# A change to a kernel

A Trainium2 kernel in raw Bass. Each change is traced through the code before it is run; then its result is given, and at the end why.

## The inputs

From the reference program:

~~~python
D_MODEL = 2048
BATCH = 1
SEQ = 256
DEPTH = 2
DEC_BATCH = 8
DEC_SEQ = 1
PAST_LEN = 2048
PAGE_SIZE = 128
N_EVEN = (DEPTH + 1) // 2
N_ODD = DEPTH // 2
HEAD_DIM = 128
H_A = D_MODEL // (2 * HEAD_DIM)
DK_A = HEAD_DIM
DV_A = HEAD_DIM
H_B = D_MODEL // (2 * HEAD_DIM)
DH_B = HEAD_DIM
MOBA_BLOCK = 256
MOBA_TOPK = 3
MOBA_QCHUNK = 16
ROT_DIM = DH_B // 4
ROPE_THETA = 500000.0
H_C = 8
DK_C = D_MODEL // H_C
DV_C = D_MODEL // H_C
RET_THETA = 10000.0
SCAN_CHUNK = 64
D_FF = 256 * ((8 * D_MODEL // 3 + 255) // 256)
CONV_W = 3
EPS = 1e-6
A_W = H_A * DK_A
B_W = H_B * DH_B
EVEN_IN = 4 * A_W + 3 * B_W
ODD_IN = 2 * H_C * DK_C + 2 * H_C * DV_C
PAGES_PER_BLOCK = MOBA_BLOCK // PAGE_SIZE
kernel_name = 'hgrn2_moba_retention_convffn_step'
_drawn_inputs = setup_inputs
def setup_inputs(seed: int = 0) -> dict:
    key = jax.random.key(seed)
    ks = jax.random.split(key, 24)
    f32 = jnp.float32
    n_pages = PAST_LEN // PAGE_SIZE
    used = DEC_BATCH * n_pages
    n_pool = used + max(1, used // 4)
    def nrm(k, shape, s):
        return jax.random.normal(k, shape, f32) * s
    perm = jax.random.permutation(ks[0], n_pool)
    page_table = perm[:used].reshape(DEC_BATCH, n_pages).astype(jnp.int32)
    return {
        'x_prompt': nrm(ks[1], (BATCH, SEQ, D_MODEL), 1.0),
        'x_sample': nrm(ks[2], (DEC_BATCH, DEC_SEQ, D_MODEL), 1.0),
        'cache_k': nrm(ks[3], (N_EVEN, n_pool, PAGE_SIZE, H_B, DH_B), 1.0),
        'cache_v': nrm(ks[4], (N_EVEN, n_pool, PAGE_SIZE, H_B, DH_B), 1.0),
        'page_table': page_table,
        'state_hgrn': nrm(ks[5], (N_EVEN, DEC_BATCH, H_A, DK_A, DV_A), 0.5),
        'state_ret': nrm(ks[6], (N_ODD, DEC_BATCH, H_C, DK_C, DV_C), 1.0),
        'state_conv': nrm(ks[7], (DEPTH, DEC_BATCH, CONV_W - 1, D_FF), 1.0),
        'norm_mix': 1.0 + nrm(ks[8], (DEPTH, D_MODEL), 0.05),
        'norm_ffn': 1.0 + nrm(ks[9], (DEPTH, D_MODEL), 0.05),
        'norm_final': 1.0 + nrm(ks[10], (D_MODEL,), 0.05),
        'w_in_even': nrm(ks[11], (N_EVEN, D_MODEL, EVEN_IN), D_MODEL ** -0.5),
        'w_out_even': nrm(ks[12], (N_EVEN, A_W + B_W, D_MODEL), (A_W + B_W) ** -0.5),
        'gn_hgrn': 1.0 + nrm(ks[13], (N_EVEN, A_W), 0.05),
        'lb_hgrn': nrm(ks[14], (N_EVEN, A_W), 0.5),
        'w_in_odd': nrm(ks[15], (N_ODD, D_MODEL, ODD_IN), D_MODEL ** -0.5),
        'w_out_odd': nrm(ks[16], (N_ODD, H_C * DV_C, D_MODEL), (H_C * DV_C) ** -0.5),
        'gn_ret': 1.0 + nrm(ks[17], (N_ODD, H_C * DV_C), 0.05),
        'w_ffn_in': nrm(ks[18], (DEPTH, D_MODEL, 2 * D_FF), D_MODEL ** -0.5),
        'conv_w': nrm(ks[19], (DEPTH, CONV_W, D_FF), CONV_W ** -0.5),
        'conv_b': nrm(ks[20], (DEPTH, D_FF), 0.01),
        'w_ffn_out': nrm(ks[21], (DEPTH, D_FF, D_MODEL), D_FF ** -0.5),
    }
def setup_inputs(seed=0):
    import zlib
    import numpy as np
    out = dict(_drawn_inputs(seed))
    spreads = {}
    factors = {'conv_b': 7.269}
    for name, (base, spread) in spreads.items():
        noise = np.random.default_rng([zlib.crc32(name.encode()), seed]).standard_normal(out[name].shape)
        drawn = base * np.exp(spread * noise) if base else spread * noise
        out[name] = jnp.asarray(drawn.astype(out[name].dtype))
    for name, factor in factors.items():
        out[name] = (out[name] * factor).astype(out[name].dtype)
    return out
~~~

## The kernel

This version passes the check below. Parts that the changes do not touch are left out, as marked.

~~~python
from contextlib import ExitStack
import numpy as np
import concourse.bass as bass
from concourse import mybir
F32 = mybir.dt.float32
F32R = mybir.dt.float32r
I32 = mybir.dt.int32
ALU = mybir.AluOpType
ACT = mybir.ActivationFunctionType
AX_X = mybir.AxisListType.X
P = 128
SEQ, DEC = 256, 8
TOK = SEQ + DEC
D_MODEL, D_FF = 2048, 5632
MT = D_MODEL // P
FT = D_FF // P
HEADS = 8
PAGES = 16
PAGE = 128
BLOCKS = 8
TOPK = 3
CHUNK = 64
NCH = SEQ // CHUNK
LEVELS = 6
EPS = 1e-6
RK = 256
SLOTS = 8
UNIT = 4 * P
BIG = 1e30
# ... lines 30 to 35 stand in the diff
V_GNH = 5 * MT
V_GNR = V_GNH + HEADS
V_CONV = V_GNR + 2 * HEADS
V_ALL = V_CONV + 2 * 4 * FT
Z_QB, Z_KB, Z_VB, Z_QA, Z_FA, Z_IA, Z_GA = (HEADS * n for n in range(7))
ZE = 7 * HEADS
Z_Q, Z_K, Z_V, Z_G = range(0, 8, 2)
ZH = 8
ZO = ZH * HEADS
class Steps:
    def __init__(self, sem, names):
        self.sem, self.names, self.K = sem, list(names), len(names)
        self.index = {n: k + 1 for k, n in enumerate(self.names)}
        assert len(self.index) == self.K
        self.next = 0
    def start(self, engine):
        engine.sem_inc(self.sem, 1)
    def one(self, name):
        assert self.names[self.next % self.K] == name, (self.names[self.next % self.K], name)
        self.next += 1
        return 1
# ... lines 57 to 60 left out
class Phase:
    def __init__(self, kind, weights, first, tiles, ktu, src, t0):
        self.kind, self.w, self.first, self.n, self.ktu, self.src, self.t0 = kind, weights, first, tiles, ktu, src, t0
        self.u0 = 4 * t0
    def end(self):
        return self.t0 + self.n
def hybrid_step(nc, x_in, vecs, conv_state, w_even_in, w_even_out, w_odd_in, w_odd_out, w_f0_in, w_f0_o0, w_f0_o1,
                w_f0_o2, w_f1_in, w_f1_o0, w_f1_o1, w_f1_o2, cache_k, cache_v, page_table, state_hgrn, state_ret,
                c_ident, c_eye8, c_eye4, c_pairs, c_eye, c_blk, c_causal, c_rope_b, c_perm, c_rope_c, c_decay, c_sdec, c_gamma,
                c_level, c_reset, y_out, kT_out, vT_out, hgrn_p_out, hgrn_s_out, ret_p_out, ret_s_out, conv_out):
    ctx = ExitStack()
    with ctx:
        def sb(name, shape, dt=F32, stack=ctx):
            return stack.enter_context(nc.sbuf_tensor(name, shape, dt))
        def sem(name):
            return ctx.enter_context(nc.semaphore(name))
        with ExitStack() as part:
            EL = sb("EL", [P, LEVELS, SEQ], F32, part)
            Sst = sb("Sst", [P, NCH, P], F32, part)
            rows8 = sb("rows8", [P, 8, P], F32, part)
            S0 = sb("S0", [P, DEC, P], F32, part)
        vm8, om = rows8[0:8, :, :], rows8[32:40, :, :].rearrange("p b e -> p (b e)")
        raw = sb("raw", [P, SLOTS, UNIT])
# ... lines 84 to 89 stand in the diff
            sm = sb("sm", [P, 384], F32, part)
            pT = sb("pT", [P, 384], F32, part)
            vtok = sb("vtok", [P, 2, P], F32, part)
            blk = sb("blk", [P, 2 * P], F32, part)
            mx2 = sb("mx2", [P, 2], F32, part)
            nmx = sb("nmx", [P, 2], F32, part)
            lsum = sb("lsum", [P, 2], F32, part)
            rl = sb("rl", [P, 2], F32, part)
        with ExitStack() as part:
            G = sb("G", [P, DEC, BLOCKS, HEADS], F32, part)
            cmp = sb("cmp", [P, DEC, BLOCKS, HEADS], F32, part)
            rank = sb("rank", [P, DEC, BLOCKS, HEADS], F32, part)
        sb("ring_space", [P, 2 * SLOTS, UNIT])
        x = sb("x", [P, MT, TOK])
        hA = (sb("hA_hi", [P, MT, TOK], F32R), sb("hA_lo", [P, MT, TOK], F32R))
        vec = sb("vec", [P, V_ALL])
        with ExitStack() as part:
            v_spare0 = sb("v_spare0", [P, HEADS * P], F32, part)
        rstd = sb("rstd", [P, TOK])
        acc = sb("acc", [P, TOK])
        sq = sb("sq", [P, TOK])
# ... lines 111 to 114 left out
        with ExitStack() as part:
            def se(name, shape, dt=F32):
                return sb(name, shape, dt, part)
# ... lines 118 to 120 left out
            with ExitStack() as sub:
# ... lines 122 to 140 left out
            with ExitStack() as sub:
# ... lines 142 to 145 left out
            with ExitStack() as sub:
# ... lines 147 to 173 left out
        with ExitStack() as part:
            def so(name, shape, dt=F32):
                return sb(name, shape, dt, part)
# ... lines 177 to 200 left out
        with ExitStack() as part:
            def sf(name, shape, dt=F32):
                return sb(name, shape, dt, part)
# ... lines 204 to 213 left out
        st = [ctx.enter_context(nc.psum_tensor(f"stream{n}", [P, 512], F32)) for n in range(2)]
        m = [ctx.enter_context(nc.psum_tensor(f"mix{n}", [P, 512], F32)) for n in range(6)]
        phases = []
        def add(kind, w, first, tiles, ktu, src):
            phases.append(Phase(kind, w, first, tiles, ktu, src, phases[-1].end() if phases else 0))
            return phases[-1]
        E_IN = add("z_even", w_even_in, 0, ZE, 4, hA)
        E_OUT = add("out_norm_hB", w_even_out, 0, MT, 4, hA)
        def ffn(w_in, w_o, last):
            a = [add("ffn_hid1", w_in, 0, 2 * CHUNKS[0], 4, hB),
# ... lines 224 to 227 left out
                 add(last, w_o[2], 0, MT, 3, hid1)]
# ... lines 229 to 242 left out
        raw_landed = [sem(f"raw_landed{n}") for n in range(SLOTS // 2)]
        hi_done, lo_done, unit_used, tile_free = sem("hi_done"), sem("lo_done"), sem("unit_used"), sem("tile_free")
# ... lines 245 to 303 left out
        def col(t):
            return vec[:, bass.ds(t, 1)]
# ... lines 306 to 311 left out
        def _(sp):
# ... lines 313 to 315 left out
            def hgrn_states():
                sp.wait_ge(lo_done, 4 * ZE)
# ... lines 318 to 337 left out
            def load_pair(p, i):
                for half in range(4):
                    n = p.ktu * P
                    row = i * 2 + (p.first + half // 2)
                    if not (isinstance(i, int) and p is phases[0] and i == 0):
                        row = row if isinstance(i, int) else sp.snap(row)
                        sp.wait_ge(lo_done, i * 8 + (p.u0 + 2 * half + 2 - SLOTS))
                        if p is E_OUT and isinstance(i, int):
                            raw_released(half)
                    src = p.w[bass.ds(row, 1), half % 2, :, :].rearrange("o p (s n) -> p (o s) n", s=2)
                    sp.dma_start(raw[:, 2 * half:2 * half + 2, 0:n], src).then_inc(raw_landed[half], 16)
            for p in phases:
                peeled = p is E_IN or p is E_OUT
                if p is E_OUT:
                    hgrn_states()
                if peeled:
                    load_pair(p, 0)
                with sp.Fori(1 if peeled else 0, p.n // 2) as i:
                    load_pair(p, i)
            for c in range(4):
                sp.wait_ge(y_ready, 4 * c + 4)
                sp.dma_start(y_out[:, 4 * c:4 * c + 4, :], x[:, 4 * c:4 * c + 4, :]).then_inc(y_stored, 16)
            sp.wait_ge(y_stored, 64)
        @block.tensor
        def _(pe):
# ... lines 363 to 369 stand in the diff
                for k in range(4):
                    pe.wait_ge(lo_done, 8 * i + (p.u0 + 4 * j + k + 1))
                    for q in range(p.ktu):
                        kt, c = k * p.ktu + q, slice(q * P, (q + 1) * P)
                        hi, lo = whi[:, 4 * j + k, c], wlo[:, 4 * j + k, c]
                        first, last = kt == 0, kt == 4 * p.ktu - 1
                        if p is E_IN and isinstance(i, int) and i == 0 and j == 0:
# ... lines 377 to 382 stand in the diff
                    ins.then_inc(unit_used, 1)
            def stream(p, a, b):
                with pe.Fori(a, b) as i:
                    for j in range(2):
                        stream_tile(p, i, j)
            def norm_sum(n):
                if n < 4:
                    pe.wait_ge(NV.sem, NV.before(MT * n))
                    pe.wait_ge(NA.sem, NA.before(MT * n))
                else:
                    pe.wait_ge(XV.sem, XV.before(MT))
                mm(m[5][:, 0:TOK], ones[:, :], acc[:, :], start=True, stop=True).then_inc(norm_summed, 1)
            def stream_under_norm(p, n):
                pe.wait_ge(NV.sem, NV.before(MT * n - 1))
                pe.wait_ge(NA.sem, NA.before(MT * n - 1))
                stream_tile(p, 0, 0, last_k=n)
                norm_sum(n)
                stream_tile(p, 0, 1)
                stream(p, 1, p.n // 2)
            def rope(first, turn0):
                for half in range(2):
                    for t in range(4):
# ... lines 405 to 407 left out
                        mm(m[t][0:32, 0:TOK], perm[:, :], ze[0:32, first + 4 * half + t, :], start=True, stop=True).then_inc(RP, 1)
            def attention_scores(h):
# ... lines 410 to 412 left out
                mm(st[1][:, 0:P], q_[:, 0:P], k_[:, 0:P], start=True, stop=False, skip_group_check=True)
                mm(st[1][:, P:384], q_[:, P:SEQ], k_[:, 0:SEQ], start=False, stop=True, skip_group_check=True)\
# ... lines 415 to 426 left out
            def attention_out(h):
                pe.wait_ge(BA.sem, BA.at("pT", h))
                mm(st[1][:, 0:SEQ], vtok[:, 0, :], pT[:, 0:SEQ], start=True, stop=False, skip_group_check=True)
                mm(st[1][:, P:SEQ], vtok[:, 1, :], pT[:, SEQ:384], start=False, stop=True, skip_group_check=True)\
                    .then_inc(BP.sem, BP.one("o"))
            def value_pages(b, first, last):
                if first == 0:
# ... lines 434 to 436 left out
                for g in range(first, last):
                    n = PAGES * b + g
                    pe.wait_ge(v_landed[n % VSLOTS], 16 * (n // VSLOTS + 1))
                    for j in range(4):
                        ins = mm(st[0][32 * j:32 * j + 8, 0:2 * P], Pb[:, g * HEADS:(g + 1) * HEADS], v_slot(n)[:, j * 2 * P:(j + 1) * 2 * P],
                                 start=(g == 0), stop=(g == PAGES - 1), tile_position=(0, 32 * j))
                    ins.then_inc(v_used, 1)
            def value_columns(b):
# ... lines 445 to 447 left out
                for h in range(HEADS):
                    ins = mm(m[5][:, SEQ + h:SEQ + h + 1], om[:, h * P:(h + 1) * P], ones[32:40, 0:1], start=(h == 0), stop=(h == HEADS - 1),
                             skip_group_check=True)
                ins.then_inc(o8_ready, 1)
            def hgrn_head(h):
# ... lines 453 to 466 left out
                for c, banks in enumerate(((0, 1), (3, 4))):
                    for l in range(LEVELS + 1):
                        s = slice(c * P, (c + 1) * P)
                        k_, q_ = (EL[:, l, s], QE[:, l, s]) if l < LEVELS else (ka[par][:, s], ze[:, Z_QA + h, s])
                        ins = mm(m[banks[l // 4]][:, (l % 4) * P:(l % 4 + 1) * P], k_, q_, start=(l % 4 == 0),
# ... lines 472 to 477 left out
                for c in range(NCH):
                    r = slice((c % 2) * CHUNK, (c % 2 + 1) * CHUNK)
                    ins = mm(m[4 - c % 2][:, (c // 2) * P:(c // 2 + 1) * P], hk[r, c // 2, :], hv[r, c // 2, :], start=(c < 2),
                             stop=(c >= NCH - 2), skip_group_check=True)
                ins.then_inc(HP.sem, HP.one("U"))
                for k, w in enumerate("ab"):
                    mm(m[1 + k][:, :], kv8[:, 0:P], vm8[:, 4 * k:4 * k + 4, :], start=True, stop=True)\
# ... lines 485 to 488 left out
                for c in range(2):
                    mm(m[5][:, c * P:(c + 1) * P], hv[:, c, :], Aatt[:, c, :], start=(c == 0), stop=False, skip_group_check=True)
                for c in range(1, NCH):
                    ins = mm(m[5][:, c * CHUNK:(c + 1) * CHUNK], Sst[:, c - 1, :], qdec[:, c * CHUNK:(c + 1) * CHUNK],
# ... lines 493 to 496 left out
                for b in range(DEC):
                    ins = mm(m[3][0:8, 0:P], qm[:, b, :], S0[:, b, :], start=(b == 0), stop=(b == DEC - 1))
# ... lines 499 to 501 left out
                mm(m[4][:, 0:8], so8[:, :], ident[0:8, 0:8], start=True, stop=True).then_inc(HP.sem, HP.one("so_turned"))
                value_pages(h, 12, 16)
                pe.wait_ge(HA.sem, HA.at("square", h))
                mm(m[0][:, 0:TOK], ones[:, :], t1[:, :], start=True, stop=True).then_inc(HP.sem, HP.one("ssum"))
                attention_out(h)
                value_columns(h)
            def retention_stage(h, par, stage):
# ... lines 509 to 516 left out
                elif stage == 1:
                    pe.wait_ge(QV.sem, QV.at("kx2", h))
                    for d in range(2):
                        mm(m[0][:, 0:SEQ], kr[:, d, 0:P], qr[:, d, 0:SEQ], start=(d == 0), stop=False, skip_group_check=True)
                    for d in range(2):
                        ins = mm(m[0][:, SEQ:384], kr[:, d, P:SEQ], qr[:, d, P:SEQ], start=False, stop=(d == 1), skip_group_check=True)
# ... lines 523 to 532 left out
                elif stage == 2:
                    pe.wait_ge(QV.sem, QV.at("att", h))
                    pe.wait_ge(QA.sem, QA.at("v_rows", h))
                    for e in range(2):
                        mm(m[3][:, e * SEQ:(e + 1) * SEQ], rv[:, 0, e * P:(e + 1) * P], aT[:, 0:SEQ], start=(e == 0),
                           stop=False, skip_group_check=True)
                        ins = mm(m[3][:, e * SEQ + P:(e + 1) * SEQ], rv[:, 1, e * P:(e + 1) * P], aT[:, SEQ:384], start=False,
# ... lines 540 to 542 left out
                    for d in range(2):
                        for s in range(2):
                            ins = mm(m[4][:, d * RK:(d + 1) * RK], rk_[:, s, d * P:(d + 1) * P], rv[:, s, :],
# ... lines 546 to 557 left out
                elif stage == 5:
                    pe.wait_ge(QA.sem, QA.at("ro3", h))
                    for e in range(2):
                        ins = mm(m[0][:, e * 8:(e + 1) * 8], ro4[:, e * P:(e + 1) * P], eye4[:, :], start=(e == 0), stop=(e == 1),
# ... lines 562 to 564 left out
                    for e in range(2):
                        ins = mm(m[1][:, 0:TOK], ones[:, :], roT[:, e, :], start=(e == 0), stop=(e == 1))
                    ins.then_inc(QP.sem, QP.one("ssum"))
                elif stage == 6:
                    pe.wait_ge(QA.sem, QA.at("square", h))
                    for e in range(2):
                        ins = mm(m[2][:, 0:TOK], ones[:, :], kr[:, e, :], start=(e == 0), stop=(e == 1))
                    ins.then_inc(QP.sem, QP.one("vsum"))
            def sample_updates(d, banks):
                for q in range(4):
                    r = slice(32 * q, 32 * q + 8)
                    mm(m[banks[q]][:, :], rkv[r, d * P:(d + 1) * P], rvm[r, :, :], start=True, stop=True, tile_position=(32 * q, 0))\
                        .then_inc(QP.sem, QP.one(f"kv{d}_{q}"))
            def sample_out(d):
                for b in range(DEC):
                    c = 32 * (b % 4)
                    ins = mm(m[3][c:c + 8, 0:RK], rqm[:, d, b, :], R0[:, d, b, :], start=(b < 4 and d == 0),
# ... lines 582 to 585 left out
            for j in range(2):
                stream_tile(E_IN, 0, j)
                if j == 0:
                    pe.wait_ge(first_squares, 4)
                    for t in range(MT):
                        ins = mm(m[5][:, 0:TOK], ones[:, :], ze[:, t, :], start=(t == 0), stop=(t == MT - 1))
                    ins.then_inc(norm_summed, 1)
            stream(E_IN, 1, 4)
            pe.wait_ge(tile_free, HEADS)
            rope(Z_QB, 0)
            pe.wait_ge(RV.sem, RV.before(HEADS))
            for h in range(HEADS):
                ins = tr(m[4 + h // 4][0:8, (h % 4) * P:(h % 4 + 1) * P], ze[:, Z_QB + h, SEQ:TOK], ident[:, :])
            ins.then_inc(q8_turned, 1)
            def spread_query():
                for k in range(2):
                    ins = mm(m[4 + k][:, :], ones[0:8, :], qm8[:, k * 512:(k + 1) * 512], start=True, stop=True)
                ins.then_inc(q_spread, 1)
            pe.wait_ge(q_picked, 1)
            spread_query()
            for j in range(2):
                stream_tile(E_IN, 4, j)
# ... lines 608 to 614 stand in the diff
                        spread_query()
            stream(E_IN, 26, 28)
            pe.wait_ge(tile_free, ZE)
            pe.wait_ge(q_copied, DEC)
            rope(Z_KB, HEADS)
            pe.wait_ge(RV.sem, RV.before(2 * HEADS))
            pe.wait_ge(s_saved, DEC)
            pe.wait_ge(SV.sem, SV.at("qk"))
            mm(m[0][:, 0:64], ones[:, :], qk[:, :, :], start=True, stop=True).then_inc(SP_.sem, SP_.one("own"))
            Sv = S[:, :, :, :].rearrange("p b (j two) h -> p b j two h", two=2)
            for k in range(2):
                ins = mm(m[1][:, :], ones[:, :], Sv[:, :, :, k, :], start=(k == 0), stop=(k == 1))
            ins.then_inc(SP_.sem, SP_.one("gates"))
            pe.wait_ge(SV.sem, SV.at("tmax"))
            tr(m[2][0:64, 0:P], mxt[:, :, :].rearrange("p b h -> p (b h)"), ident[:, :]).then_inc(SP_.sem, SP_.one("mxT"))
            pe.wait_ge(SV.sem, SV.at("diag"))
            mm(m[3][:, 0:64], ones[0:64, :], dg[:, :], start=True, stop=True).then_inc(SP_.sem, SP_.one("mxb"))
            pe.wait_ge(SV.sem, SV.at("tsum"))
            mm(m[4][:, 0:64], ones[:, :], mxt[:, :, :], start=True, stop=True).then_inc(SP_.sem, SP_.one("den"))
            pe.wait_ge(SV.sem, SV.before(1))
            for h in range(HEADS):
# ... lines 636 to 650 left out
            def project(h, s):
                stream_tile(O_IN, h * (ZH // 2) + s // 2, s % 2)
            pe.wait_ge(NV.sem, NV.before(MT * 2 - 1))
            pe.wait_ge(NA.sem, NA.before(MT * 2 - 1))
            stream_tile(O_IN, 0, 0, last_k=2)
# ... lines 656 to 672 left out
            stream(O_OUT, 0, MT // 2)
            for p in F1:
                if p.src is not hB:
                    pe.wait_ge(FV.sem, FV.before(p.need))
                if p is F1[0]:
                    stream_under_norm(p, 3)
                else:
                    stream(p, 0, p.n // 2)
            norm_sum(4)
        @block.scalar
        def _(act):
            A = nc.scalar.activation
            for steps in (NA, FA, BA, GA, HA, SA, TA, QA, IA):
                steps.start(act)
            for dst, src in consts:
                act.dma_start(dst, src).then_inc(const_landed, 16)
            def hi_tile(p, i, j):
                for k in range(4):
                    if k % 2 == 0:
                        act.wait_ge(raw_landed[2 * j + k // 2], 16 * i + 16 * (p.u0 // 8 + 1))
                    if not (isinstance(i, int) and p.u0 + 8 * i == 0):
# ... lines 694 to 699 stand in the diff
                A(tile(dst[0], t), tile(x, t), ACT.Copy, scale=col(t + g)).then_inc(NA.sem, NA.one("hi"))
            def rough_root(n):
                act.wait_ge(IV.sem, IV.at("var", n))
                A(sq[:, :], var[:, :], ACT.Ln).then_inc(IA.sem, IA.one("ln"))
                act.wait_ge(IA.sem, IA.at("ln", n))
                A(rstd[:, :], sq[:, :], ACT.Exp, scale=-0.5).then_inc(IA.sem, IA.one("rough"))
            def evac(p, i, j):
                t = 2 * i + j
                if p.kind.startswith("out_"):
                    n, g = p.norm
                    act.wait_ge(tile_free, t + (p.t0 + 1))
                    if p.kind == "out_final":
                        act.wait_ge(XV.sem, XV.before(t))
                        A(sq[:, :], tile(x, t), ACT.Square).then_inc(NFA, 1)
                    else:
                        norm_tile(n, t, g, hB if p.kind == "out_norm_hB" else hA)
                elif p.kind.startswith("ffn") and j == 0:
                    pair = i + p.pair0
                    act.wait_ge(FV.sem, FV.before(pair + FT * p.layer))
                    A(ab_s[:, :, 0:2], tile(cst, pair, 0, 2 * DEC).rearrange("p (b c) -> p b c", c=2), ACT.Copy)\
                        .then_inc(FA.sem, FA.one("history"))
                elif p.kind.startswith("ffn"):
# ... lines 722 to 725 left out
                    A(tile(cout, pair, 0, PAD), ab[:, SEQ:SEQ + PAD], ACT.Copy).then_inc(FA.sem, FA.one("new_p"))
                    A(tile(cout, pair, PAD, PAD + 2 * DEC).rearrange("p (b c) -> p b c", c=2), ab_s[:, :, 1:3], ACT.Copy)\
# ... lines 728 to 731 left out
                    A(tile(hid1[0] if p.kind == "ffn_hid1" else hA[0], i), ug[:, :], ACT.Copy).then_inc(FA.sem, FA.one("hid_hi"))
            def body(p):
                with act.Fori(0, p.n // 2 - 1) as i:
                    for j in range(2):
                        hi_tile(p, i + 1, j)
                        evac(p, i, j)
            def turn_over(p, nxt):
                for j in range(2):
                    if nxt is not None:
                        hi_tile(nxt, 0, j)
                    evac(p, p.n // 2 - 1, j)
            def attention_exp(h):
                act.wait_ge(BV.sem, BV.at("negmax", h))
                for k, (a, b) in enumerate(((0, P), (P, 384))):
                    A(sm[:, a:b], sm[:, a:b], ACT.Exp, bias=nmx[:, k:k + 1], scale=P ** -0.5, accum_out=lsum[:, k:k + 1])\
                        .then_inc(BA.sem, BA.one(f"exp{k}"))
            def attention_rows(h):
                act.wait_ge(BP.sem, BP.at("v_turned", h))
                A(vtok[:, :, :], st[1][:, 0:SEQ].rearrange("p (s e) -> p s e", s=2), ACT.Copy).then_inc(BA.sem, BA.one("v_rows"))
            def attention_weights(h):
                act.wait_ge(BP.sem, BP.at("p_turned", h))
                A(pT[:, :], st[1][:, 0:384], ACT.Copy).then_inc(BA.sem, BA.one("pT"))
            def attention_out(h):
                act.wait_ge(BP.sem, BP.at("o", h))
                A(hA[0][:, HEADS + h, 0:SEQ], st[1][:, 0:SEQ], ACT.Copy).then_inc(BA.sem, BA.one("o_hi"))
            def hgrn_gates(h, piece):
                par = h % 2
                if piece == 0:
# ... lines 760 to 762 left out
                    A(g2[:, :], g1[:, :], ACT.Exp, scale=-1.0).then_inc(GA.sem, GA.one("exp"))
                    act.wait_ge(GA.sem, GA.at("exp", h))
                    A(g1[:, :], g2[:, :], ACT.Ln, bias=1.0).then_inc(GA.sem, GA.one("ln"))
                elif piece == 1:
                    act.wait_ge(GV.sem, GV.at("mxf", h))
                    A(ka[par][:, :], g2[:, :], ACT.Exp, scale=-1.0).then_inc(GA.sem, GA.one("ka"))
# ... lines 769 to 774 left out
            def take_weights(b):
                if b:
                    act.wait_ge(v_used, PAGES * b)
                A(Pb[:, :], S[:, b, :, :].rearrange("p g h -> p (g h)"), ACT.Copy).then_inc(pb_ready, 1)
            def hgrn_head(h):
                par, more = h % 2, h + 1 < HEADS
                act.wait_ge(HP.sem, HP.at("k_turned", h))
                A(hv[:, :, :], m[2][:, 0:SEQ].rearrange("p (s e) -> p s e", s=2), ACT.Copy).then_inc(HA.sem, HA.one("v_rows"))
                A(hk[:, :, :], m[2][:, SEQ:2 * SEQ].rearrange("p (s e) -> p s e", s=2), ACT.Copy).then_inc(HA.sem, HA.one("k_rows"))
                act.wait_ge(HP.sem, HP.at("t8", h))
                A(kv8[:, :], m[5][0:8, 0:2 * P], ACT.Copy).then_inc(HA.sem, HA.one("kv8"))
# ... lines 786 to 794 left out
                A(so8[:, :], m[3][0:8, 0:P], ACT.Copy).then_inc(HA.sem, HA.one("so8"))
                A(oT[:, 0:SEQ], m[5][:, 0:SEQ], ACT.Copy).then_inc(HA.sem, HA.one("o_p"))
                attention_weights(h)
                act.wait_ge(HP.sem, HP.at("so_turned", h))
                A(oT[:, SEQ:TOK], m[4][:, 0:8], ACT.Copy).then_inc(HA.sem, HA.one("o_s"))
# ... lines 800 to 807 left out
                A(t1[:, :], t2[:, :], ACT.Exp, scale=-0.5).then_inc(HA.sem, HA.one("rough"))
                attention_out(h)
                act.wait_ge(o8_ready, h + 1)
                A(oS[:, :, h], m[5][:, SEQ:SEQ + HEADS], ACT.Copy).then_inc(v_saved, 1)
                act.wait_ge(HV.sem, HV.at("gated", h))
                A(hA[0][:, h, :], t2[:, :], ACT.Copy).then_inc(HA.sem, HA.one("o_hi"))
# ... lines 814 to 819 left out
            def retention_stage(h, par, stage, more=True):
                z = ZH * par
                if stage == 0:
# ... lines 823 to 827 left out
                    A(rv[:, :, :], m[1][:, :].rearrange("p (s e) -> p s e", s=2), ACT.Copy).then_inc(QA.sem, QA.one("v_rows"))
                elif stage == 1:
                    act.wait_ge(QP.sem, QP.at("t8", h))
                    for q in range(4):
                        A(rkv[32 * q:32 * q + 8, :], m[5][0:8, :], ACT.Copy).then_inc(QA.sem, QA.one(f"kv{q}"))
                elif stage == 2:
# ... lines 834 to 837 left out
                    A(roT[:, :, 0:SEQ], m[3][:, :].rearrange("p (e t) -> p e t", e=2), ACT.Copy).then_inc(QA.sem, QA.one("o_p"))
                    act.wait_ge(QP.sem, QP.at("sfin", h))
                    A(Sf[:, :, :], m[4][:, :].rearrange("p (d e) -> p d e", d=2), ACT.Copy).then_inc(QA.sem, QA.one("sfin"))
# ... lines 841 to 844 left out
                elif stage == 4:
                    act.wait_ge(QP.sem, QP.at("so", h))
                    for q in range(4):
                        A(ro4[32 * q:32 * q + 8, :], m[3][32 * q:32 * q + 8, 0:RK], ACT.Copy).then_inc(QA.sem, QA.one(f"ro{q}"))
# ... lines 849 to 851 left out
                elif stage == 5:
                    act.wait_ge(QP.sem, QP.at("so_turned", h))
                    A(roT[:, :, SEQ:TOK], m[0][:, 0:16].rearrange("p (e t) -> p e t", e=2), ACT.Copy).then_inc(QA.sem, QA.one("o_s"))
                    act.wait_ge(QV.sem, QV.at("oc", h))
                    A(kr[:, :, :], roT[:, :, :], ACT.Square).then_inc(QA.sem, QA.one("square"))
                elif stage == 6:
# ... lines 858 to 860 left out
                    A(qr[:, 0, :], r1[:, :], ACT.Exp, scale=-0.5).then_inc(QA.sem, QA.one("rough"))
# ... lines 862 to 864 left out
                elif stage == 7:
                    act.wait_ge(r_sf_stored, 16 * h + 16)
                    act.wait_ge(QV.sem, QV.at("gated", h))
                    A(mixed[0][:, bass.ds(h * 2, 2), :], qr[:, :, :], ACT.Copy).then_inc(QA.sem, QA.one("o_hi"))
            act.wait_ge(vec_landed, 16)
            for c in range(4):
                act.wait_ge(x_landed[c], 16)
                for t in range(4 * c, 4 * c + 4):
                    A(hA[0][:, t, :], x[:, t, :], ACT.Copy, scale=vec[:, V_MIX0 + t:V_MIX0 + t + 1]).then_inc(first_hi, 1)
                if c == 0:
                    hi_tile(E_IN, 0, 0)
            for c in range(4):
                A(ze[:, 4 * c:4 * c + 4, :], x[:, 4 * c:4 * c + 4, :], ACT.Square).then_inc(first_squares, 1)
            hi_tile(E_IN, 0, 1)
            rough_root(0)
            act.wait_ge(const_landed, 16 * N_CONST)
            def pick_query(b):
                act.wait_ge(q_spread, b)
                A(qm8[:, :], qt8[:, :], ACT.Copy, scale=eye8[:, bass.ds(b, 1)]).then_inc(q_picked, 1)
            def copy_query(b):
                act.wait_ge(q_spread, b + 1)
                act.wait_ge(k_used, PAGES * b)
                for k in range(2):
                    ins = A(qbc[:, k * 512:(k + 1) * 512], m[4 + k][:, :], ACT.Copy)
                ins.then_inc(q_copied, 1)
            for i in range(1, 5):
                for j in range(2):
                    hi_tile(E_IN, i, j)
            act.wait_ge(q8_turned, 1)
            for k in range(2):
                ins = A(qt8[:, k * 512:(k + 1) * 512], m[4 + k][0:8, :], ACT.Copy)
            ins.then_inc(q8_saved, 1)
            act.wait_ge(q8_saved, 1)
            pick_query(0)
            copy_query(0)
            with act.Fori(0, 7) as b:
# ... lines 901 to 907 stand in the diff
                    hi_tile(E_IN, i, j)
            act.wait_ge(tile_free, ZE)
            A(ze[:, Z_IA:Z_IA + HEADS, :], ze[:, Z_IA:Z_IA + HEADS, :], ACT.Silu).then_inc(gates_squashed, 1)
            A(ze[:, Z_GA:Z_GA + HEADS, :], ze[:, Z_GA:Z_GA + HEADS, :], ACT.Sigmoid).then_inc(gates_squashed, 1)
            nc.scalar.preload_act_table_set("natural_log_exp_and_others")
            act.wait_ge(unit_used, 4 * ZE)
            act.wait_ge(k_used, PAGES * DEC)
            act.wait_ge(gates_squashed, 2)
            act.wait_ge(SP_.sem, SP_.at("own"))
            A(own[:, :, :], m[0][:, 0:64].rearrange("p (h b) -> p b h", h=HEADS), ACT.Copy).then_inc(SA.sem, SA.one("own"))
            act.wait_ge(SP_.sem, SP_.at("gates"))
            A(G[:, :, :, :].rearrange("p b j h -> p (b j h)"), m[1][:, :], ACT.Copy).then_inc(SA.sem, SA.one("G"))
            hgrn_gates(0, 0)
            hgrn_gates(0, 1)
            act.wait_ge(SV.sem, SV.at("oshift"))
            A(S[:, :, :, :], S[:, :, :, :], ACT.Exp, scale=P ** -0.5).then_inc(SA.sem, SA.one("exp"))
            A(po[:, :, :], po[:, :, :], ACT.Exp, scale=P ** -0.5).then_inc(SA.sem, SA.one("oexp"))
            hgrn_gates(0, 2)
            act.wait_ge(SV.sem, SV.before(1))
            take_weights(0)
            for h in range(HEADS):
                hgrn_head(h)
            act.wait_ge(TV.sem, TV.at("sum"))
            A(hA[0][:, HEADS:MT, SEQ:TOK], oS2[:, :, :], ACT.Copy).then_inc(TA.sem, TA.one("hi"))
            act.wait_ge(kv_stored, 32)
            act.wait_ge(om_ready, 4 * DEC)
            for j in range(2):
                hi_tile(E_OUT, 0, j)
# ... lines 936 to 947 left out
            def project(h, s):
                if isinstance(h, int) and h == HEADS - 1 and s >= ZH - 2:
                    hi_tile(O_OUT, 0, s % 2)
                else:
                    hi_tile(O_IN, h * (ZH // 2) + (s // 2 + 1), s % 2)
# ... lines 953 to 964 left out
                retention_stage(HEADS - 1, 1, s, more=False)
            act.wait_ge(QV.sem, QV.before(HEADS))
            act.wait_ge(r_s0_stored, 32 * HEADS)
            act.wait_ge(r_sf_stored, 16 * HEADS)
            body(O_OUT)
            turn_over(O_OUT, F1[0])
            rough_root(3)
            for a, b in zip(F1, F1[1:] + [None]):
                if a is F1[0]:
                    act.wait_ge(cst_landed, 32)
                body(a)
                turn_over(a, b)
            rough_root(4)
        @block.vector
        def _(dve):
            v = nc.vector
            for steps in (NV, FV, RV, BV, GV, HV, SV, TV, QV, IV, XV):
                steps.start(dve)
            def lo_tile(p, i, j):
                for k in range(4):
                    dve.wait_ge(hi_done, 8 * i + (p.u0 + 4 * j + k + 1))
# ... lines 986 to 991 stand in the diff
            def norm_tile(n, t, g, dst):
                dve.wait_ge(NA.sem, t * 2 + NA.at("hi", MT * (n - 1)))
                v.scalar_tensor_tensor(out=tile(dst[1], t), in0=tile(x, t), scalar=col(t + g),
                                       in1=tile(dst[0], t).bitcast(F32), op0=ALU.mult, op1=ALU.subtract)\
                    .then_inc(NV.sem, NV.one("lo"))
                dve.wait_ge(NA.sem, t * 2 + NA.at("square", MT * (n - 1)))
                dve.wait_ge(NV.sem, t * 2 + NV.at("lo", MT * (n - 1)))
                v.tensor_tensor(acc[:, :], acc[:, :], sq[:, :], ALU.add).then_inc(NV.sem, NV.one("sum"))
            def norm_factor(n):
                dve.wait_ge(norm_summed, n + 1)
                v.tensor_scalar(var[:, :], m[5][:, 0:TOK], 1.0 / D_MODEL, EPS, ALU.mult, ALU.add).then_inc(IV.sem, IV.one("var"))
            def refine(root, square, a, b, count, steps, turn):
                v.scalar_tensor_tensor(out=a, in0=square, scalar=-0.5, in1=root, op0=ALU.mult, op1=ALU.mult)\
                    .then_inc(count.sem, count.one(steps[0]))
                dve.wait_ge(count.sem, count.at(steps[0], turn))
                v.tensor_tensor(b, a, root, ALU.mult).then_inc(count.sem, count.one(steps[1]))
                dve.wait_ge(count.sem, count.at(steps[1], turn))
                v.scalar_tensor_tensor(out=root, in0=b, scalar=1.5, in1=root, op0=ALU.add, op1=ALU.mult)\
                    .then_inc(count.sem, count.one(steps[2]))
            def norm_root(n):
                dve.wait_ge(IA.sem, IA.at("rough", n))
                refine(rstd[:, :], var[:, :], sq[:, :], root_tmp[:, :], IV, ("n1", "n2", "rstd"), n)
                dve.wait_ge(IV.sem, IV.at("rstd", n))
            def evac(p, i, j):
                t = 2 * i + j
                if not p.kind.startswith("ffn") or j == 0:
                    dve.wait_ge(unit_used, 4 * t + (p.u0 + 4))
                bank = st[j]
                if p.kind.startswith("z_"):
                    v.tensor_tensor(tile(ze if p.kind == "z_even" else zo, t), bank[:, 0:TOK], rstd[:, :], ALU.mult)\
                        .then_inc(tile_free, 1)
                elif p.kind.startswith("out"):
                    v.tensor_tensor(tile(x, t), bank[:, 0:TOK], tile(x, t), ALU.add).then_inc(tile_free, 1)
# ... lines 1025 to 1032 left out
                elif j == 0:
# ... lines 1034 to 1037 left out
                    v.tensor_tensor(ab[:, PAD:PAD + SEQ], bank[:, 0:SEQ], rstd[:, 0:SEQ], ALU.mult)\
                        .then_inc(FV.sem, FV.one("a_prompt"))
                    v.tensor_tensor(ab_s[:, :, 2], bank[:, SEQ:TOK], rstd[:, SEQ:TOK], ALU.mult).then_inc(tile_free, 1)
                    dve.wait_ge(FA.sem, FA.at("history", turn))
                    dve.wait_ge(tile_free, 2 * i + (p.t0 + 1))
                    v.tensor_scalar(cv1[:, :], ab[:, 0:CONV_OUT], col(pair + w), col(pair + (w + 3 * FT)), ALU.mult, ALU.add)\
                        .then_inc(FV.sem, FV.one("c1"))
                    dve.wait_ge(FV.sem, FV.at("c1", turn))
                    v.scalar_tensor_tensor(out=cv2[:, :], in0=ab[:, 1:1 + CONV_OUT], scalar=col(pair + (w + FT)), in1=cv1[:, :],
                                           op0=ALU.mult, op1=ALU.add).then_inc(FV.sem, FV.one("c2"))
                    dve.wait_ge(FV.sem, FV.at("c2", turn))
                    v.scalar_tensor_tensor(out=cv1[:, :], in0=ab[:, 2:2 + CONV_OUT], scalar=col(pair + (w + 2 * FT)), in1=cv2[:, :],
                                           op0=ALU.mult, op1=ALU.add).then_inc(FV.sem, FV.one("c3"))
                else:
                    pair = i + p.pair0
                    turn = pair + FT * p.layer
                    dve.wait_ge(unit_used, 4 * t + (p.u0 + 4))
                    v.tensor_tensor(bt[:, :], bank[:, 0:TOK], rstd[:, :], ALU.mult).then_inc(tile_free, 1)
# ... lines 1056 to 1070 left out
            def body(p):
                with dve.Fori(0, p.n // 2 - 1) as i:
                    for j in range(2):
                        lo_tile(p, i + 1, j)
                        evac(p, i, j)
            def turn_over(p, nxt):
                for j in range(2):
                    if nxt is not None:
                        lo_tile(nxt, 0, j)
                    evac(p, p.n // 2 - 1, j)
            def rope(first, turn0):
                with dve.Fori(0, 2) as half:
                    for t in range(4):
                        n = half * 4 + (turn0 + t)
                        z_ = ze[0:32, bass.ds(half * 4 + (first + t), 1), :].rearrange("p o n -> p (o n)")
# ... lines 1086 to 1215 left out
            def select_blocks():
# ... lines 1217 to 1219 left out
                last = "rank0"
                for i in range(BLOCKS):
                    dve.wait_ge(SV.sem, SV.at(last))
                    if i > 0:
                        v.tensor_tensor(cmp[:, :, 0:i, :], G[:, :, i:i + 1, :].to_broadcast([P, DEC, i, HEADS]), G[:, :, 0:i, :],
                                        ALU.is_gt).then_inc(SV.sem, SV.one(f"gt{i}"))
                        last = f"gt{i}"
                    if i < BLOCKS - 1:
# ... lines 1228 to 1230 left out
                        last = f"ge{i}"
                    dve.wait_ge(SV.sem, SV.at(last))
# ... lines 1233 to 1237 left out
                    last = f"add{i}"
                dve.wait_ge(SV.sem, SV.at(last))
# ... lines 1240 to 1274 left out
            def retention_stage(h, par, stage):
                z = ZH * par
                if stage == 0:
                    for w, first, dst, s in (("q", z + Z_Q, qr, 1.0), ("k", z + Z_K, kr, RK ** -0.5)):
                        x1, x2 = zo[:, first, :], zo[:, first + 1, :]
# ... lines 1280 to 1310 left out
                elif stage in (2, 3):
                    dve.wait_ge(r_s0_landed, 32 * h + 32)
                    d = stage - 2
                    for q, bank in enumerate(((1, 2, 5, 0), (1, 2, 5, 4))[d]):
                        dve.wait_ge(QP.sem, QP.at(f"kv{d}_{q}", h))
                        v.scalar_tensor_tensor(out=R0[:, d, 2 * q:2 * q + 2, :], in0=R0[:, d, 2 * q:2 * q + 2, :],
                                               scalar=gam[:, bass.ds(h, 1)], in1=m[bank][:, :].rearrange("p (b e) -> p b e", b=2),
# ... lines 1318 to 1329 left out
                elif stage == 7:
                    dve.wait_ge(QV.sem, QV.at("rstd", h))
                    for e in range(2):
                        ins = v.scalar_tensor_tensor(out=roT[:, e, :], in0=roT[:, e, :], scalar=col(h * 2 + (V_GNR + e)), in1=qr[:, 0, :],
# ... lines 1334 to 1338 left out
                    v.tensor_tensor(mixed[1][:, bass.ds(h * 2, 2), :], qr[:, :, :], mixed[0][:, bass.ds(h * 2, 2), :].bitcast(F32),
                                    ALU.subtract).then_inc(QV.sem, QV.one("o_lo"))
            v.memset(ones[:, :], 1.0).then_inc(consts_set, 1)
            for t in range(MT):
                dve.wait_ge(first_hi, t + 1)
                v.scalar_tensor_tensor(out=hA[1][:, t, :], in0=x[:, t, :], scalar=vec[:, V_MIX0 + t:V_MIX0 + t + 1],
                                       in1=hA[0][:, t, :].bitcast(F32), op0=ALU.mult, op1=ALU.subtract).then_inc(first_lo, 1)
                if t == 3:
                    lo_tile(E_IN, 0, 0)
            lo_tile(E_IN, 0, 1)
            norm_factor(0)
            norm_root(0)
            with dve.Fori(0, 4) as i:
                for j in range(2):
                    lo_tile(E_IN, i + 1, j)
                    evac(E_IN, i, j)
            dve.wait_ge(const_landed, 16 * N_CONST)
            dve.wait_ge(tile_free, HEADS)
            rope(Z_QB, 0)
            share = (3, 3, 3, 3, 2, 2)
            with dve.Fori(0, 7) as b:
# ... lines 1360 to 1366 stand in the diff
                        g += 1
                save_scores(b)
            dve.wait_ge(q_copied, DEC)
            for n in range(4):
                lo_tile(E_IN, 26 + n // 2, n % 2)
                evac(E_IN, 25 + n // 2, n % 2)
                for g in range(4 * n, 4 * n + 4):
                    score_page(DEC - 1, g)
            turn_over(E_IN, None)
            save_scores(DEC - 1)
            dve.wait_ge(tile_free, ZE)
            rope(Z_KB, HEADS)
            dve.wait_ge(RV.sem, RV.before(2 * HEADS))
            v.tensor_tensor(qk[:, :, :], ze[:, Z_QB:Z_QB + HEADS, SEQ:TOK], ze[:, Z_KB:Z_KB + HEADS, SEQ:TOK], ALU.mult)\
                .then_inc(SV.sem, SV.one("qk"))
            v.tensor_copy(vs[:, :, :], ze[:, Z_VB:Z_VB + HEADS, SEQ:TOK]).then_inc(SV.sem, SV.one("vs"))
            dve.wait_ge(SV.sem, SV.at("vs"))
            dve.wait_ge(unit_used, 4 * ZE)
            dve.wait_ge(hc_landed, 48)
            dve.wait_ge(gates_squashed, 2)
            select_blocks()
# ... lines 1388 to 1406 left out
            for j in range(2):
                lo_tile(E_OUT, 0, j)
# ... lines 1409 to 1423 left out
            def project(h, par, s):
                if isinstance(h, int) and h == HEADS - 1 and s >= ZH - 2:
                    lo_tile(O_OUT, 0, s % 2)
                else:
                    lo_tile(O_IN, h * (ZH // 2) + (s // 2 + 1), s % 2)
                dve.wait_ge(unit_used, 4 * ZH * h + (O_IN.u0 + 4 * s + 4))
                v.tensor_tensor(zo[:, ZH * par + s, :], st[s % 2][:, 0:TOK], rstd[:, :], ALU.mult).then_inc(tile_free, 1)
            dve.wait_ge(unit_used, 4 * F0[-1].end())
# ... lines 1432 to 1463 left out
            with dve.Fori(0, MT) as t:
                v.scalar_tensor_tensor(out=tile(x, t), in0=tile(x, t), scalar=col(t + V_FINAL), in1=rstd[:, :],
                                       op0=ALU.mult, op1=ALU.mult).then_inc(y_ready, 1)
        @block.gpsimd
        def _(pool):
            pool.dma_start(pt[:, :], page_table).then_inc(pt_landed, 16)
            pool.wait_ge(pt_landed, 16)
            def load_page(cache, ring, b, g, landed, used, first):
                page = pool.snap(pool.value_load(pt[0:1, bass.ds(b * PAGES + g, 1)], min_val=0, max_val=cache.shape[0] - 1))
                if not first:
# ... lines 1474 to 1485 left out
            pool.wait_ge(unit_used, 4 * ZE)
            pool.wait_ge(lo_done, 4 * ZE)
# ... lines 1488 to 1505 left out
            pool.wait_ge(unit_used, 4 * F0[-1].end())
# ... lines 1507 to 1578 left out
    A, B = 4 * HEADS * P, HEADS * P
# ... lines 1580 to 1618 left out
~~~

## The check

Each version is built for the chip and then run in the instruction-level simulator with its race detector on. The run must end, and the outputs must be finite and agree with the reference within bounds. A version can fail by a data race, a semaphore race, a deadlock, NaN or inf, wrong values, a read of memory that it has not written, or a refusal by the build. The simulator fills memory that was never written with NaN and refuses most reads of bytes that still belong to an earlier tile. The race detector takes semaphore waits and drains, with what follows from them, as order. Queue order serves between TensorE's matmuls and transposes, except in the row-tile case below; on another engine it does not order a compute instruction's write after an earlier compute instruction's read, whatever the distance. It also counts as data races, when nothing orders them, two engines on one PSUM bank and 32-partition quadrant, reads included; two matmuls from different row tiles of one tiling mode into one bank and quadrant; and two Pool instructions in which different Q7 cores both read or both write the same 16 partitions, the cores being counted from each operand's start partition. A wait on an engine's compute instruction covers its earlier compute instructions. Most reads of SBUF or PSUM bytes last written under another tensor's name are refused, padding included.

## Change 1, to the kernel above

~~~diff
--- before.py
+++ after.py
@@ -30,6 +30,7 @@
 CHUNKS = (16, 16, 12)
 PAD = 2
 VSLOTS = 7
+WHOLE = (1, 5)
 CONV_COLS = PAD + SEQ + 3 * DEC
 CONV_OUT = CONV_COLS - 2
 V_MIX0, V_FFN0, V_MIX1, V_FFN1, V_FINAL = (MT * n for n in range(5))
@@ -84,6 +85,8 @@
         with ExitStack() as part:
             whi = sb("whi", [P, SLOTS, UNIT], F32R, part)
             wlo = sb("wlo", [P, SLOTS, UNIT], F32R, part)
+        with ExitStack() as part:
+            wgain = sb("wgain", [P, SLOTS, UNIT], F32, part)
         with ExitStack() as part:
             QE = sb("QE", [P, LEVELS, SEQ], F32, part)
             vring = sb("vring", [P, VSLOTS - 2, HEADS * P], F32, part)
@@ -363,7 +366,7 @@
             mm, tr = nc.tensor.matmul, nc.tensor.transpose
             for steps in (BP, HP, SP_, QP):
                 steps.start(pe)
-            def stream_tile(p, i, j, last_k=None):
+            def stream_tile(p, i, j, last_k=None, whole=False):
                 bank = st[j][:, 0:TOK]
                 if not (isinstance(i, int) and p.t0 + 2 * i + j < 2):
                     pe.wait_ge(tile_free, 2 * i + (p.t0 + j - 1))
@@ -377,6 +380,9 @@
                             pe.wait_ge(first_lo, kt + 1)
                         if last_k is not None and last:
                             pe.wait_ge(NV.sem, NV.at("lo", MT * last_k - 1))
+                        if whole:
+                            ins = mm(bank, wgain[:, 4 * j + k, c], x[:, kt, :], start=first, stop=last)
+                            continue
                         mm(bank, hi, p.src[0][:, kt, :], start=first, stop=False)
                         mm(bank, hi, p.src[1][:, kt, :], start=False, stop=False)
                         ins = mm(bank, lo, p.src[0][:, kt, :], start=False, stop=last)
@@ -608,7 +614,7 @@
             with pe.Fori(0, 7) as b:
                 for c in range(3):
                     for j in range(2):
-                        stream_tile(E_IN, b * 3 + (5 + c), j)
+                        stream_tile(E_IN, b * 3 + (5 + c), j, whole=2 * c + j in WHOLE)
                     if c == 1:
                         pe.wait_ge(q_picked, b + 2)
                         pe.wait_ge(q_copied, b + 1)
@@ -694,6 +700,15 @@
                         act.wait_ge(unit_used, 8 * i + (p.u0 + 4 * j + k + 1 - SLOTS))
                     n = p.ktu * P
                     A(whi[:, 4 * j + k, 0:n], raw[:, 4 * j + k, 0:n], ACT.Copy).then_inc(hi_done, 1)
+            def gain_tile(p, i, j):
+                for k in range(4):
+                    if k % 2 == 0:
+                        act.wait_ge(raw_landed[2 * j + k // 2], 16 * i + 16 * (p.u0 // 8 + 1))
+                    act.wait_ge(unit_used, 8 * i + (p.u0 + 4 * j + k + 1 - SLOTS))
+                    for q in range(4):
+                        c = slice(q * P, (q + 1) * P)
+                        ins = A(wgain[:, 4 * j + k, c], raw[:, 4 * j + k, c], ACT.Copy, scale=col(V_MIX0 + 4 * k + q))
+                    ins.then_inc(hi_done, 1)
             def norm_tile(n, t, g, dst):
                 act.wait_ge(NV.sem, t * 2 + NV.before(MT * (n - 1)))
                 A(sq[:, :], tile(x, t), ACT.Square).then_inc(NA.sem, NA.one("square"))
@@ -901,7 +916,10 @@
                 pick_query(b + 1)
                 for c in range(3):
                     for j in range(2):
-                        hi_tile(E_IN, b * 3 + (5 + c), j)
+                        if 2 * c + j in WHOLE:
+                            gain_tile(E_IN, b * 3 + (5 + c), j)
+                        else:
+                            hi_tile(E_IN, b * 3 + (5 + c), j)
                 copy_query(b + 1)
             for i in (26, 27):
                 for j in range(2):
@@ -986,6 +1004,9 @@
                     n = p.ktu * P
                     v.tensor_tensor(wlo[:, 4 * j + k, 0:n], raw[:, 4 * j + k, 0:n], whi[:, 4 * j + k, 0:n].bitcast(F32),
                                     ALU.subtract).then_inc(lo_done, 1)
+            def pass_tile(p, i, j):
+                dve.wait_ge(hi_done, 8 * i + (p.u0 + 4 * j + 4))
+                dve.sem_inc(lo_done, 4)
             def clear_sum(n):
                 dve.wait_ge(norm_summed, n)
                 v.memset(acc[:, :], 0.0).then_inc(acc_cleared, 1)
@@ -1360,7 +1381,10 @@
                 g = 0
                 dve.wait_ge(q_copied, b + 1)
                 for n, k in enumerate(share):
-                    lo_tile(E_IN, b * 3 + (5 + n // 2), n % 2)
+                    if n in WHOLE:
+                        pass_tile(E_IN, b * 3 + (5 + n // 2), n % 2)
+                    else:
+                        lo_tile(E_IN, b * 3 + (5 + n // 2), n % 2)
                     evac(E_IN, b * 3 + (4 + n // 2), n % 2)
                     for _ in range(k):
                         score_page(b, g)
~~~

### Trace

1. The diff, hunk by hunk.
   - `WHOLE = (1, 5)`: a constant.
   - `wgain`, [P, 8, 512] F32, in its own closing stack right after `whi`/`wlo`.
   - `stream_tile` gains `whole`: one matmul of `wgain` with `x` into `st[j]`, in place of three.
   - PE loop `Fori(0, 7)`: passes `whole=2 * c + j in WHOLE`.
   - ACT `gain_tile`: writes `wgain`, reads `raw` and `vec`, increments `hi_done`.
   - ACT loop: chooses `gain_tile` or `hi_tile`.
   - DVE `pass_tile`: waits on `hi_done`, then `sem_inc(lo_done, 4)`.
   - DVE loop: chooses `pass_tile` for n in `WHOLE`.

2. Space and aliasing. The stack that holds `whi` and `wlo` closes, so `wgain` starts where `whi` starts. `wgain` takes 8*512*4 = 16384 bytes, the size of `whi`. `ring_space`, [P, 16, 512], later reserves 32768 bytes over both. There is no growth. The region is shared by `whi` and `wgain`, so the order and the names of accesses need a check.

3. Which tiles are whole? 2c+j = 1 gives c=0, j=1; 5 gives c=2, j=1. Trip b=0: tiles (5,1) and (7,1). Middle b=3: (14,1) and (16,1). Last b=6: (23,1) and (25,1). DVE's n has n//2 = c and n%2 = j, so all three engines choose the same tiles. All are j=1, slots 4 to 7.

4. Names. Could a read meet bytes last written as the other tensor? `gain_tile` writes four 128-column pieces for each k, all 512 columns of slots 4..7, and PE reads exactly these as `wgain`. For tile (6,1) `hi_tile` rewrites slots 4..7 as `whi`, n = 512, before DVE and PE read `whi`. After (25,1), tile (26,1) does the same. The slices `hi` and `lo` in a whole tile are only formed, not read. Each read has a full write under its own name.

5. Arithmetic. The old tile computes W^T times (x * gain), since `hA` holds x scaled by `vec[:, V_MIX0 + t]`, split into hi and lo. The new one scales weight partitions by column V_MIX0 + 4k + q. With ktu = 4, PE's kt = 4k + q: k=0,q=0 is 0; k=2,q=1 is 9; k=3,q=3 is 15. The gain belongs to the contraction row, which is the partition of the weight tile, so the product is the same. `rstd` is still applied in `evac`. The product of two F32 operands replaces the three split products, so accuracy does not drop.

6. Operand legality. Both operands are F32 in SBUF, as in `mm(m[5][:, 0:TOK], ones[:, :], acc[:, :], ...)`. The output has 264 columns, 1056 bytes, within one 2 KiB bank. Start is at kt=0 and stop at kt=15. ACT `Copy` with a [P,1] scale is legal by the engine's scale-and-bias form.

7. Is `x` ready and unchanged? PE waits `first_squares` at 4 before the bulk of E_IN; ACT issues those squares after `x_landed[c]` for every c. The first visible writes of `x` after its load come with E_OUT's `evac`, gated by `unit_used`. `vec` is covered on ACT by `vec_landed`. The access closes.

8. ACT overwriting the shared slot. For (5,1), k=0, `gain_tile` waits `unit_used` >= 40+4+0+1-8 = 37, the PE use of (4,1), k=0. PE reached it only after `lo_done` 37, so DVE's read of `whi` is also finished. For (6,1), k=0, `hi_tile` waits 48+4+1-8 = 45, PE's use of `wgain` slot 4. `ins` is the q=3 matmul and TensorE finishes matmuls in order, so the increment covers all four.

9. Raw slots. SP for i=6, half=2 waits `lo_done` >= 48+6-8 = 46 before rewriting slots 4,5. For (5,1) the count jumps from 44 to 48 after `hi_done` >= 48. Every ACT read of these raw slots is then complete. `gain_tile` waits `raw_landed` at k=0 and k=2 with the same value as `hi_tile`.

10. Counts. Each trip has six tiles and 24 units. `hi_done` rises 24; `lo_done` rises 16 from subtractions and 8 from two `sem_inc` of 4; `unit_used` rises 24. PE for (5,1), k=0 waits `lo_done` 45 and gets 48 by way of ACT's `hi_done`. At the last trip (25,1), u=204..207, the count reaches 208 and (26,0) starts from 208. No drift follows.

11. Cycle? `pass_tile` for (5,1) needs `hi_done` 48, which needs `unit_used` 40, thus PE through (4,1), thus `tile_free` 8 and `lo_done` 40. Both precede it on DVE. The replaced `lo_tile` needed the same at k=3. No cycle.

12. Can `sem_inc` overtake the increments of `lo_tile(5,0)`, units 41..44? The PSUM page of the Trainium skill warns that a sequencer-only increment waits only for dispatch of earlier instructions. If it overtook, `lo_done` 44 could be met with no subtraction done, a semaphore race. The `hi_done` 48 wait does not close this: it reaches back only to `lo_done` 40. `evac(4,0)` waits on `unit_used` 36, which does not close it either.

13. Between the two stand `evac(4,0)` and three calls of `score_page`; before n=5 there are two. Its body is left out. It must form scores per head from a page and `qbc`; if that is a product followed by a reduction on DVE, the reduction needs a wait on the product's completion, and such a wait covers every earlier DVE instruction, the four subtractions included. The printed lines show neither the wait nor its absence, so no failure is shown.

14. `wlo` slots 4..7 stay untouched in a whole tile. `lo_tile(6,1)` overwrites them after `hi_done` 53 and up, which follows `unit_used` 45, beyond PE's last read in (4,1). Ordered.

15. Weighing. Values, names, counts and slot reuse close. The riskiest new access is the bare `sem_inc(lo_done, 4)` behind subtractions still in flight. It closes only through a completion wait inside `score_page`, which is likely but unseen. The forecast is a pass, with a semaphore race as the main alternative.

Verdict before the run: it passes the check (chance of passing: 72 in 100).

### Result

The version failed with a semaphore race.

~~~text
SemaphoreRace: DVE (I-10904) increments semaphore 114:lo_done from 44 to 48 and is not ordered after SP (I-17918)'s wait for it >= 42, which can be met by DVE (I-10841) (incremented it to 41), DVE (I-10845) (incremented it to 42) and also by this update: on hardware the wait may pass after either.
~~~

## Trying a fix

Step 12 found it. DVE I-10904 is `pass_tile`'s `dve.sem_inc(lo_done, 4)`, 44 to 48; SP I-17918's wait for 42 counts subtractions I-10841 and I-10845. Step 13's hoped-for cover is absent. The increment needs DVE to wait for 44 first; one helper mends n=1 and n=5.

~~~diff
--- before.py
+++ after.py
@@ -1007,4 +1007,5 @@
             def pass_tile(p, i, j):
                 dve.wait_ge(hi_done, 8 * i + (p.u0 + 4 * j + 4))
+                dve.wait_ge(lo_done, 8 * i + (p.u0 + 4 * j))
                 dve.sem_inc(lo_done, 4)
             def clear_sum(n):
~~~

For tile (5,1) the new wait is for 40 + 4 = 44, which the four subtractions of `lo_tile(5,0)` reach without further help, so it adds no cycle. The `sem_inc` is then ordered after every increment that a wait for 41 to 44 counts; (7,1) waits for 60 likewise. Counts and space stay as they are. The remaining risk is a second fault hidden by this one, such as the shared `whi`/`wgain` bytes, though their accesses appear ordered. Chance of passing: 87 in 100.

The patched version passed the check.

The pass confirms that with the wait for 44 in `pass_tile` no race is left in the simulator; the patched version was not run on a chip. The patch cures the fault, and adds only the order that the bare increment lacked. `gain_tile`, the whole tiles and the single matmul all stay. Given up is only that the DVE sequencer could run on past subtractions still in flight. Both calls go through the one mended helper.

## Why change 1 failed

The deciding rule is in the Trainium skill's PSUM page: a sequencer-only increment waits for earlier instructions to be dispatched, not completed. An increment that a wait did not count, and that could meet it in place of one it counted, must be ordered after that wait or after the increments it counted. Before the change every step of `lo_done` in these tiles was attached to a subtraction and came at its completion. SP's wait guards `raw` slots 0 and 1, which the first two subtractions of tile (5,0) read. By that rule a chip could be harmed too, with overwritten weights; not run.

The trace in hindsight. The forecast was wrong although step 12 reached the cause, down to the count of 44 with no subtraction done, and showed that neither the `hi_done` wait nor `evac` closes it. Step 13 then supposed that `score_page` holds a product and a dependent reduction with a wait that covers the subtractions, and step 15 called that wait likely. It was never established, and the result shows that nothing in between orders the increment. The printed `pass_tile` has no wait on `lo_done`, which was the evidence to rest on.

Step 9 was incomplete, and its jump "from 44 to 48" was not established. It checked SP only at i=6, half=2 (wait for 46), where ACT's reads are the only ones of slots 4 and 5 in tile (5,1), so its claim about those reads holds. The subtractions in `lo_tile(E_IN, 5, 0)` read `raw` too, in slots 0 to 3. Half=0 gives 48 + 0 + 2 - 8 = 42, and that wait guards slots which may still be being read. Step 10 carried the same assumption that the four subtractions had already counted; its totals are right. Step 15 was therefore false where it said that counts and slot reuse close.

To carry over. When compute instructions that increment a semaphore are replaced in part by a bare `sem_inc` on the same semaphore, check for a wait that proves the earlier increments complete or that orders the `sem_inc` after the waits that count them, and test every waiter whose threshold the early sum could reach. An unseen wait is no ground for a pass.
